# A change to a kernel

A Trainium2 kernel in raw Bass. Each change is traced through the code before it is run; then its result is given, and at the end why.

## The inputs

From the reference program:

~~~python
D_MODEL = 1024
BATCH = 1
SEQ = 256
DEPTH = 1
GRID_W = 64
CTX_LEN = 256
ATT_HEADS = 8
ATT_KV_HEADS = 2
ATT_GROUP = ATT_HEADS // ATT_KV_HEADS
ATT_HEAD_DIM = 64
ATT_WIDTH = ATT_HEADS * ATT_HEAD_DIM
ATT_KV_WIDTH = ATT_KV_HEADS * ATT_HEAD_DIM
WINDOW = 128
BLOCK = 128
ROPE_BASE = 10000.0
HG_WIDTH = D_MODEL // 2
HG_EXPAND = 128
HG_HEADS = HG_WIDTH // HG_EXPAND
CHUNK = 64
D_FF = 2816
N_MOD = 9
IN_WIDTH = ATT_WIDTH + 2 * ATT_KV_WIDTH + 5 * HG_WIDTH + 2 * D_MODEL
EPS = 1e-6
NEG_INF = -1e30
DEPTH_2 = 2
Q_BLOCK = 128
NEG_INF_2 = -1e30
LN_EPS = 1e-5
RMS_EPS = 1e-6
MLA_HEADS = 4
MLA_Q_RANK = 256
MLA_KV_RANK = 128
MLA_NOPE = 64
MLA_ROPE = 32
MLA_V = 64
ROPE_THETA = 10000.0
SB_HEADS = 4
SB_DIM = 64
SW_Q_HEADS = 8
SW_KV_HEADS = 2
SW_DIM = 64
SW_WINDOW = 128
DF_HEADS = 4
DF_DIM = 32
DF_VDIM = 2 * DF_DIM
A_WIDTH = MLA_HEADS * MLA_V
B_WIDTH = SB_HEADS * SB_DIM
C_WIDTH = SW_Q_HEADS * SW_DIM
D_WIDTH = DF_HEADS * DF_VDIM
N_BRANCH = 4
N_EXPERTS = 32
TOP_K = 2
def setup_inputs(seed=0):
    out = dict(first_inputs(seed))
    for name, value in second_inputs(seed + 1).items():
        if name != "x":
            out[name + "_2"] = value
    return out
def setup_inputs(seed=0):
    import zlib
    import numpy as np
    out = dict(_drawn_inputs(seed))
    spreads = {}
    factors = {'norm_pre': 3.391,
     'norm_post': 3.667,
     'attn_sink': 8.0,
     'hgrn_lb_fwd': 4.74,
     'hgrn_lb_bwd': 3.657,
     'hgrn_norm': 4.477,
     'mla_q_norm_2': 8.0,
     'mla_kv_norm_2': 8.0,
     'sw_sinks_2': 7.076,
     'df_lq1_2': 5.989,
     'df_lk1_2': 4.456,
     'df_lq2_2': 8.0,
     'df_lk2_2': 8.0,
     'df_subln_2': 8.0,
     'b_gate_2': 8.0,
     'ln1_b_2': 2.895,
     'ln2_b_2': 3.519}
    for name, (base, spread) in spreads.items():
        noise = np.random.default_rng([zlib.crc32(name.encode()), seed]).standard_normal(out[name].shape)
        drawn = base * np.exp(spread * noise) if base else spread * noise
        out[name] = __import__('jax').numpy.asarray(drawn.astype(out[name].dtype))
    for name, factor in factors.items():
        out[name] = (out[name] * factor).astype(out[name].dtype)
    return out
~~~

## The kernel

This version passes the check below. Parts that the changes do not touch are left out, as marked.

~~~python
import itertools
from collections import namedtuple
from contextlib import ExitStack
import concourse.bass as bass
import numpy as np
from concourse import mybir
P = 128
D = 1024
KD = D // P
T = 256
D_FF = 2816
FT = D_FF // P
EPS = 1e-6
LN_EPS = 1e-5
BANK = 512
# ... lines 16 to 24 left out
EXPERTS, GROUPS, PER_GROUP, D_EXPERT = 32, 8, 4, 256
SLOTS_AT = (0, 256, 384, 512, 576, 640, 704, 768)
N_SLOTS = 800
# ... lines 28 to 33 stand in the diff
BRANCH_TILES = (2, 2, 4, 2)
HALF = 2048
DENSE = [("c", 0, 4 * 416), ("c", 1, 4 * 416), ("sbqk", 0, HALF), ("sbqk", 1, HALF), ("v", 0, 4 * 384), ("v", 1, 4 * 384),
# ... lines 37 to 40 left out
N_DENSE = len(DENSE)
# ... lines 42 to 47 left out
COLS = {}
# ... lines 49 to 59 left out
    def take(self, *banks):
        jobs = []
        for b in banks:
            jobs.append((b, self.used[b]))
            self.used[b] += 1
        return jobs
class Units:
# ... lines 67 to 69 left out
    def add(self, n, dmas=1):
        first = len(self.dmas)
# ... lines 72 to 76 left out
EARLY_ADA = 4
# ... lines 78 to 82 left out
        for _ in range(2):
# ... lines 84 to 88 left out
    for what, n in (("in", 11), ("out", 6)):
# ... lines 90 to 92 left out
def unit_width(unit):
    what, _, i = unit
    return 2048 if (what, i) == ("out", 5) or (what, i) == ("mix", 3) else 4096
Hidden = namedtuple("Hidden", "rank step station size ins outs first last")
def expert_order():
# ... lines 98 to 101 left out
    def whole(rank, e):
        ins, outs = (add("in", rank, e, 0),), (add("out", rank, e, 0),)
        for station in ((0, 1) if rank == 0 else (rank + 1,)):
            hidden.append(Hidden(rank, e, station, P, ins, outs, e == 0, e == PER_GROUP - 1))
    def pair(rank, j):
        ins, outs = tuple(add("in", rank, j, part) for part in range(2)), (add("out", rank, j, 0),)
# ... lines 108 to 116 left out
    ins, outs = [], []
# ... lines 118 to 171 left out
def build_program(nc, io, stop=None):
# ... lines 173 to 182 left out
    tt = nc.vector.tensor_tensor
# ... lines 184 to 186 left out
    with ExitStack() as ctx:
        def sb(name, shape, dt=fp32):
            return ctx.enter_context(nc.sbuf_tensor(name, shape, dt))
        def sem(name):
            return ctx.enter_context(nc.semaphore(name))
        with ExitStack() as raw:
            ring = raw.enter_context(nc.sbuf_tensor("ring", [P, 4, 4096], fp32))
            X = raw.enter_context(nc.sbuf_tensor("X", [P, 4, D], fp32))
            G = raw.enter_context(nc.sbuf_tensor("G", [P, 4, D], fp32))
        with ExitStack() as raw:
            raw.enter_context(nc.sbuf_tensor("below_x_hi", [P, 4 * 4096 + 4 * D], fp32))
# ... lines 198 to 205 stand in the diff
        masks = sb("masks", [P, 4, 2 * T])
        reset = masks[:, 0, :]
        window = masks[:, 1:3, :]
        causal = masks[:, 0, :].rearrange("p (t n) -> p t n", t=2)
        slide_gap = masks[:, 1, :].rearrange("p (t n) -> p t n", t=2)
# ... lines 211 to 219 stand in the diff
        lbs = sb("lbs", [P, 2, 2, 4])
        lbt = sb("lbt", [P, 3, 8])
# ... lines 222 to 256 left out
        with ExitStack() as shared:
            HT = shared.enter_context(nc.sbuf_tensor("HT", [P, KD, 2 * T], fp32))
            arena = shared.enter_context(nc.sbuf_tensor("arena", [P, 20992], fp32))
        with ExitStack() as shared:
            HT_LO = shared.enter_context(nc.sbuf_tensor("HT_LO", [P, KD, 2 * T], fp32r))
            HID_LO = shared.enter_context(nc.sbuf_tensor("HID_LO", [P, FT, 2 * T], fp32r))
            HT_HI = shared.enter_context(nc.sbuf_tensor("HT_HI", [P, KD, 2 * T], fp32r))
# ... lines 264 to 277 stand in the diff
            if len(dims) == 1:
                return v
            names = "abcd"[:len(dims)]
            return v.rearrange(f"p ({' '.join(names)}) -> p {' '.join(names)}", **dict(zip(names, dims)))
        PS = [ctx.enter_context(nc.psum_tensor(f"bank{b}", [P, BANK], fp32)) for b in range(8)]
        bank_full = [sem(f"bank_full{b}") for b in range(8)]
# ... lines 284 to 334 left out
        consts2_loaded = sem("consts2_loaded")
        angle_ready = sem("angle_ready")
# ... lines 337 to 342 stand in the diff
        x_split = sem("x_split")
        merged2_rounded = sem("merged2_rounded")
# ... lines 345 to 363 left out
        moe_loaded = [sem(f"moe_loaded{s}") for s in range(RING2)]
        moe_free = [sem(f"moe_free{s}") for s in range(RING2)]
# ... lines 366 to 376 left out
        def acquire(eng, job):
            bank, use = job
            if not (isinstance(use, int) and use == 0):
                eng.wait_ge(bank_free[bank], use)
            return PS[bank]
        def filled(eng, job):
            bank, use = job
            eng.wait_ge(bank_full[bank], use + 1)
            return PS[bank]
# ... lines 386 to 388 left out
        def full(job):
            return bank_full[job[0]], 1
        def free(job):
            return bank_free[job[0]], 1
# ... lines 393 to 396 left out
        for _ in EARLY:
            units.add(1)
        U_LAYERS = len(EARLY)
        UNIT = {unit: u for u, unit in enumerate(EARLY)}
# ... lines 401 to 427 left out
        def piece(n=1):
# ... lines 429 to 471 left out
        for _ in range(LAYERS):
            units.add(N_DENSE)
        before_layers = list(jobs.used)
        J_C = jobs.take(4, 5)
        J_CT = jobs.take(6, 7)
        J_SBQK = jobs.take(0, 1)
        J_VTOK = jobs.take(2, 3)
# ... lines 479 to 493 left out
        for n, (kind, _) in enumerate((("mla", 0), ("mla", 1), ("sw", 0), ("sw", 1), ("df", 0), ("df", 1))):
# ... lines 495 to 525 left out
        MOE_UNITS, HIDDEN = expert_order()
        N_UNITS, N_HIDDEN = len(MOE_UNITS), len(HIDDEN)
        SLOT_UNITS = [len(range(s, N_UNITS, RING2)) for s in range(RING2)]
# ... lines 529 to 531 left out
        J_UP, J_TURN, J_DOWN, J_SCATTER = [], [], {}, {}
# ... lines 533 to 554 left out
        for station, t, half in LAST_SCATTER:
# ... lines 556 to 563 left out
        FREED, free_counts = [], [0] * RING2
        for u in range(N_UNITS):
            n = up_uses.get(u, out_uses.get(u))
            if u in up_uses and u == HIDDEN[n].ins[-1]:
                FREED.append(("full", J_UP[n]))
            elif u in out_uses and HIDDEN[n].last:
                FREED.append(("full", J_DOWN[HIDDEN[n].station][1]))
# ... lines 571 to 576 stand in the diff
            return bank, L * LAYER_USES[bank] + use
        def loaded(eng, u):
            eng.wait_ge(slot_loaded[u % 4], units.loaded(u))
# ... lines 580 to 584 left out
        def released(eng, u):
            if u >= 4:
                what, n, i = EARLY[u - 4]
                if frees(u - 4):
                    eng.wait_ge(slot_free[u % 4], frees_until(u - 4))
                else:
                    eng.wait_ge(*HALF_DONE[n][2 * i + 1 if what == "in" else min(FT + 2 * i + 1, FF_HALVES - 1)])
# ... lines 592 to 601 left out
        def dense_unit(L, what, i=0):
# ... lines 603 to 605 left out
        MOE_SLOTS = [(U_LAYERS + N_DENSE + s) % 4 for s in range(4)]
# ... lines 607 to 614 left out
        for L in range(LAYERS):
# ... lines 616 to 626 left out
                    job = dict(sbqk=J_SBQK, swq=J_SWQ, swk=J_SWK, dfv=J_DFV, dfqk=J_DFQK, gate=J_G2)[what][i]
                DENSE_DONE[L, n] = last_of(L, job) if job else next_free(dense_unit(L, what, i) % 4)
# ... lines 629 to 634 stand in the diff
        SC = region(20736, KD, 32)
        MASK_F = region(8192, 15, P)
# ... lines 637 to 669 left out
        def col(name, i=0, n=1):
            first = COLS[name][0] + i
# ... lines 672 to 714 left out
        SB_E, SB_L = PB
        MERGED2 = region(11264, KD, T)
# ... lines 717 to 723 stand in the diff
        PAIR = region(1280, 16, 8)
        GROUP = region(1408, 16)
# ... lines 726 to 729 left out
        RANK = region(2048, 16, 4)
        GW = region(2176, 2, EXPERTS + PER_GROUP)
# ... lines 732 to 748 left out
        OUT_HEADS = dict(mla=4, sw=8, df=4)
        SCALE = dict(mla=MLA_DIM ** -0.5, sw=HD ** -0.5, df=32.0 ** -0.5)
# ... lines 751 to 756 stand in the diff
            return sum(MAPS[kind] for kind, _ in SOFT[:n])
        N_MAPS, N_PAIRS = maps_before(6), probs_before(6)
        @block.sync
        def _(sp):
            def load(u, dst, src, g=0):
                sp.dma_start(dst, src).then_inc(slot_loaded[u % 4], 16)
# ... lines 763 to 765 left out
            def early(first, n):
# ... lines 767 to 770 left out
            def const(dst, src):
                sp.dma_start(dst, src).then_inc(late_loaded, 16)
            sp.dma_start(X[:, 0:2, :], io["x"].rearrange("(t p) n -> p t n", p=P)).then_inc(tokens_loaded, 16)
            sp.dma_start(X[:, 2:4, :], io["ctx"].rearrange("(t p) n -> p t n", p=P)).then_inc(tokens_loaded, 16)
# ... lines 775 to 790 left out
            first = EARLY_ADA + 1
            early(first, UNIT["out", 1, 4] - first)
            sp.wait_ge(*HALF_DONE[1][FT - 1])
            for n in range(3):
                sp.dma_start(NORM_POST[:, n, :], io["norm_post"][n, :].partition_broadcast(P)).then_inc(norm_post_loaded, 16)
            first = UNIT["out", 1, 4]
            early(first, U_LAYERS - first)
            for L in range(LAYERS):
                def dense(first, n):
                    for i in range(first, first + n):
                        u, width = U_LAYERS + L * N_DENSE + i, DENSE[i][2]
                        if i >= 4:
                            sp.wait_ge(*DENSE_DONE[L, i - 4])
                        elif L:
                            sp.wait_ge(*MOE_DONE[L - 1, u % 4])
                        else:
                            sp.wait_ge(slot_free[u % 4], frees_until(u - 4))
# ... lines 808 to 810 left out
                sp.wait_ge(layer_start, L + 1)
                dense(DENSE_AT["br", 0], N_DENSE - DENSE_AT["br", 0])
                sp.wait_ge(x_ready, 8)
                sp.wait_ge(order_ready, L + 1)
                firsts = {}
                for u, (what, rank, step, part) in enumerate(MOE_UNITS):
# ... lines 817 to 819 left out
                    if u < 4:
                        sp.wait_ge(*DENSE_DONE[L, N_DENSE - 4 + s])
                    elif u == 4:
                        sp.wait_ge(ln_done, L * 4 + 2)
                    elif u == 5:
                        sp.wait_ge(bank_full[J_GATHER2[-1][0]], at(L, J_GATHER2[-1])[1] + 1)
# ... lines 826 to 836 stand in the diff
                        e, count, width = 2 * step, 2, 4 * BANK if what == "in" else 2 * D
                    elif what == "in":
                        e, count, width = 0, 4, 2 * BANK
# ... lines 840 to 845 left out
                    sp.dma_start(dst, src.rearrange("(e p) n -> p e n", p=P)).then_inc(moe_loaded[s], 16)
            for t in range(2):
                sp.wait_ge(ln_done, 4 * LAYERS - 1 + t)
                sp.dma_start(io["out"][t * P:(t + 1) * P, :], X[:, t, :]).then_inc(out_stored, 16)
            sp.wait_ge(out_stored, 16 * 2)
        @block.scalar
        def _(se):
            def const(dst, src):
                se.dma_start(dst, src).then_inc(consts_loaded, 16)
            se.dma_start(cols[:, :], io["cols"]).then_inc(cols_loaded, 16)
# ... lines 856 to 1019 left out
            for b in range(2):
# ... lines 1021 to 1033 left out
                act(OT[:, :, b * P:b * P + P], cat(J_OT[b], 4, P), ACT.Copy).then_inc(*free(J_OT[b]))
# ... lines 1035 to 1057 left out
            def rounds(L, *units_of):
                for n in units_of:
                    u, width = U_LAYERS + L * N_DENSE + n, DENSE[n][2]
                    loaded(se, u)
                    act(ring_lo[:, u % 4, HALF:HALF + width], ring[:, u % 4, 0:width], ACT.Copy).then_inc(unit_rounded, 1)
# ... lines 1063 to 1065 left out
            for i in range(4):
                filled(se, J_XT[i])
                t, k = i // 2, 4 * (i % 2)
                act(X_HI[:, k:k + 4, t * P:t * P + P], cat(J_XT[i], 4, P), ACT.Copy).then_inc(x_hi_ready, 1)
            for L in range(LAYERS):
                se.wait_ge(layer_start, L + 1)
                se.dma_start(W_UQ, io["l_w_uq"][bass.ds(L * C_Q, C_Q), :].rearrange("(k p) n -> p k n", p=P)).then_inc(layer_loaded, 16)
                se.dma_start(W_UKV, io["l_w_ukv"][bass.ds(L * C_KV, C_KV), :]).then_inc(layer_loaded, 16)
# ... lines 1074 to 1081 stand in the diff
                def normed_features(J):
                    for i in range(4):
                        filled(se, at(L, J[i]))
# ... lines 1085 to 1099 left out
                for t in range(2):
# ... lines 1101 to 1103 left out
                    act(SWV[:, t, :], ps[:, 256:384], ACT.Copy).then_inc(*free(J_VTOK[t]))
# ... lines 1105 to 1184 left out
                for i in range(4):
                    se.wait_ge(merged2_ready, L * 4 + i + 1)
                    act(MERGED2_HI[:, 2 * i:2 * i + 2, :], MERGED2[:, 2 * i:2 * i + 2, :], ACT.Copy).then_inc(merged2_rounded, 1)
# ... lines 1188 to 1191 left out
                se.dma_start(IOTA[:, :], io["iota"].partition_broadcast(P)).then_inc(iota_loaded, 16)
                for t, i in ((0, 0), (0, 1), (1, 1)):
# ... lines 1194 to 1199 left out
                    if i:
                        act(X_PARTS[:, 0, t, :], X[:, t, :], ACT.Copy).then_inc(x_rounded, 1)
# ... lines 1202 to 1206 left out
                def beside(n):
                    if n == 0:
                        for k in range(1, KD, 2):
                            scaled(TOKENS[:, k, BANK:], J_GATHER2[k], k, N_SLOTS - BANK)
                    if n == 1:
                        for i in range(5):
# ... lines 1213 to 1227 stand in the diff
                            ps = filled(se, at(L, job))
                            if half == 0 and n > FIRST_DONE:
                                filled(se, at(L, J_SCATTER[BEFORE[DOWN_DONE[n]], 1, 1]))
                            act(DOWN_PARTS[:, 0, half * BANK:half * BANK + BANK], ps[:, :], ACT.Copy).then_inc(down_rounded, 1)
# ... lines 1232 to 1234 left out
        def _(po):
# ... lines 1236 to 1307 left out
        def _(ve):
# ... lines 1309 to 1382 left out
            def split_features(n, tiles, J, after=lambda k: None):
# ... lines 1384 to 1391 left out
                def subtract(k):
# ... lines 1393 to 1529 left out
            def pairs_of(d, li):
# ... lines 1531 to 1533 left out
                first, second = (k, q) if d == 0 else (q, k)
# ... lines 1535 to 1732 left out
            for i in range(4):
                t, k = i // 2, 4 * (i % 2)
                ve.wait_ge(x_hi_ready, i + 1)
                own = slice(t * P, t * P + P)
# ... lines 1737 to 1740 left out
            for L in range(LAYERS):
# ... lines 1742 to 1802 left out
                for g in range(2):
                    for half in range(2):
                        last = ts(SWKZ[:, 2 * g + half, :], ps[:, g * T:(g + 1) * T], col("halves", half), None, ALU.mult)
                last.then_inc(*free(J_SWK[0]))
                if L:
                    residual()
                subtracts(L, 11, 12, 13)
                ps = full_at(J_DFQK[1])
                for m in range(8):
                    last = ts(DFKZ[:, m, :], ps[:, m // 4 * T:(m // 4 + 1) * T], col("quarters", m % 4), None, ALU.mult)
                last.then_inc(*free(J_DFQK[1]))
# ... lines 1814 to 1842 left out
                copy(th[:, 0, :], PS[J_SBO[0][0]][:, :]).then_inc(*free(J_SBO[0]))
# ... lines 1844 to 2055 left out
                def expert_weights():
# ... lines 2057 to 2069 left out
                    rank = RANK.rearrange("p (t g) e -> p t (g e)", t=2)
# ... lines 2071 to 2077 left out
                    own = GW[:, :, 0:EXPERTS].rearrange("p t (g e) -> p t e g", e=PER_GROUP)
# ... lines 2079 to 2112 left out
                for c in (slice(0, BANK), slice(BANK, PLACE_COLS)):
                    if c.start:
                        expert_weights()
# ... lines 2116 to 2122 stand in the diff
                    if k % 4 == 0:
                        stt(X[:, t, :], X[:, t, :], ALPHA, G[:, 0, :], ALU.mult, ALU.mult)
                    else:
                        ve.drain()
                        stt(X[:, t, :], G[:, 1, :], ALPHA, X[:, t, :], ALU.mult, ALU.add).then_inc(ln_done, 1)
# ... lines 2128 to 2136 left out
                ve.drain()
                def add(station, t, half):
                    cut = slice(half * BANK, half * BANK + BANK)
# ... lines 2140 to 2147 stand in the diff
                        elif h.size == 64:
                            by = GATE_OF[:, h.rank - 3, h.step:h.step + 1]
                        else:
                            by = GATE_OF4
                        ve.wait_ge(moe_th_ready, L * N_HIDDEN + n + 1)
                        stt(tmp[:, n % 2, 0:T], th[:, n % 2, 0:T], 1.0, ps[:, 0:T], ALU.add, ALU.mult)
                        ve.drain()
                        stt(HIDG[:, n % 2, :], tmp[:, n % 2, 0:T], by, ps[:, T:2 * T],
                            ALU.mult, ALU.mult).then_inc(*free(J_UP[n]))
# ... lines 2157 to 2162 stand in the diff
                        add(*step)
                    if DOWN_DONE[n] is not None:
                        for half in range(2):
                            job = J_DOWN[DOWN_DONE[n]][half]
                            ve.wait_ge(down_rounded, L * (2 * STATIONS) + 2 * FINISHED.index(DOWN_DONE[n]) + half + 1)
                            cut = slice(half * BANK, half * BANK + BANK)
                            tt(DOWN_PARTS[:, 1, cut], PS[job[0]][:, :], DOWN_PARTS[:, 0, cut], ALU.subtract).then_inc(*free(job))
                for station, t, half in LAST_SCATTER:
                    add(station, t, half)
                    statistics(t, half)
                    if half:
                        variance(t)
# ... lines 2175 to 2180 stand in the diff
                        tt(X[:, t, :], X[:, t, :], G[:, 3, :], ALU.add).then_inc(ln_done, 1)
                if L < LAYERS - 1:
                    normalise_tokens(1, 1)
                    normed_features(J_XT3)
                else:
                    ve.drain()
                    residual([0])
                    normalise_tokens(1, 1)
                    ve.drain()
                    residual([1])
        @block.tensor
        def _(pe):
            def ada_rows(u):
                w = loaded(pe, U_ADA[u]).rearrange("p (k n) -> p k n", k=KD)
                pe.drain()
# ... lines 2196 to 2247 left out
            def three(out, x_hi, x_lo, w_hi, w_lo, start, stop, tokens_first=False):
                for n, (x, w) in enumerate(((x_hi, w_hi), (x_lo, w_hi), (x_hi, w_lo))):
                    a, b = (x, w) if tokens_first else (w, x)
                    last = mm(out, a, b, start=start and n == 0, stop=stop and n == 2)
                return last
            def ffn_in(n, J, width, after=lambda h: None):
                for h in range(FT):
                    pe.wait_ge(half_split, halves_before(n, h) + 1)
                    u, cut = half_of(n, h)
                    w_hi = W_HI[:, h % 2, :].rearrange("p (a k n) -> p a k n", a=2, k=KD)
                    w_lo = ring_lo[:, u % 4, cut].rearrange("p (a k n) -> p a k n", a=2, k=KD)
# ... lines 2259 to 2268 left out
            def ffn_out(n, J, tiles, after=lambda m, done: None):
# ... lines 2270 to 2275 left out
                for m, some in steps:
                    pe.wait_ge(half_split, halves_before(n, FT + m) + 1)
                    u, cut = half_of(n, FT + m)
                    w_hi = W_HI[:, m % 2, :].rearrange("p (f n) -> p f n", f=2)
                    w_lo = ring_lo[:, u % 4, cut].rearrange("p (f n) -> p f n", f=2)
                    for t in some:
                        own = slice(t * P, t * P + P)
# ... lines 2283 to 2516 left out
            for L in range(LAYERS):
                def take(job):
                    return acquire(pe, at(L, job))
                def taken(job):
                    emptied(pe, at(L, job))
# ... lines 2522 to 2540 left out
                def tokens(out, w, t, c0, n, src=None, kn=KD, k0=0):
                    for k in range(kn):
                        lhs = HT[:, k, t * P:t * P + P] if src is None else src[:, k, t * P:t * P + P]
                        last = mm(out, lhs, w[:, k0 + k, c0:c0 + n], start=k == 0, stop=k == kn - 1)
                    return last
                def features(job, what, i):
                    w_hi, w_lo = split_unit(what, i, KD, 256)
# ... lines 2548 to 2554 left out
                def tokens_half(outs, what, i, width, x_hi, x_lo, jobs=None, ready=None):
                    w_hi, w_lo = split_unit(what, i, 4, width)
                    for t in range(2):
                        own = slice(t * P, t * P + P)
# ... lines 2559 to 2568 left out
                outs = [take(J_C[t])[:, 0:416] for t in range(2)]
# ... lines 2570 to 2592 left out
                outs = [take(J_VTOK[t])[:, 0:384] for t in range(2)]
# ... lines 2594 to 2608 left out
                w_hi, w_lo = split_unit("dfv", 0, KD, 256)
                for t in range(2):
                    own = slice(t * P, t * P + P)
# ... lines 2612 to 2687 left out
                def outputs(n):
                    kind, b = SOFT[n]
                    side, heads = n % 2, OUT_HEADS[kind]
                    step = 2 if kind == "df" else 1
# ... lines 2692 to 2768 left out
                for half in range(2):
                    own = J_OUT2[2 * half:2 * half + 2]
                    outs = [take(own[t])[:, :] for t in range(2)]
# ... lines 2772 to 2774 left out
                    else:
                        halves = [split_unit("out", 2 + i, 4, BANK) for i in range(2)]
                        for t in range(2):
                            cut = slice(t * P, t * P + P)
                            for k in range(KD):
                                w_hi, w_lo = halves[k // 4]
# ... lines 2781 to 2825 left out
                gather(J_GATHER, 0, BANK)
                def weights(u):
                    pe.wait_ge(moe_loaded[u % RING2], L * (16 * SLOT_UNITS[u % RING2]) + 16 * (u // RING2 + 1))
                    return RING[u % RING2]
# ... lines 2830 to 2836 stand in the diff
                        pe.drain()
                    ps = take(J_UP[n]) if part == 0 else PS[J_UP[n][0]]
                    ins = h.ins if tiles == 1 else h.ins[part * tiles // 2:(part + 1) * tiles // 2]
                    for i, u in enumerate(ins):
# ... lines 2841 to 2843 left out
                        for k in range(k0, k0 + ks):
                            for a in range(tiles):
                                lhs = TOKENS[:, k, slots:slots + h.size]
# ... lines 2847 to 2854 left out
                    if part == 1:
                        last.then_inc(*full(J_UP[n]))
                    if tiles > 1:
                        pe.drain()
                def four_part(i):
# ... lines 2860 to 2870 left out
                    else:
                        last.then_inc(*full(J_UP[FOUR]))
                    pe.drain()
                def turn(n):
                    if n == FOUR:
                        taken(J_UP[n])
                    ps = take(J_TURN[n])
                    for f in range(2):
# ... lines 2879 to 2884 stand in the diff
                        pe.drain()
                    w = [weights(u)[:, 0:(2 if tiles > 1 else 1) * 2 * D].rearrange("p (e f n) -> p e f n", f=2, n=D) for u in h.outs]
                    taken(J_TURN[n])
                    for half in range(2):
                        job = J_DOWN[h.station][half]
                        ps = take(job) if h.first else PS[job[0]]
                        cut = slice(half * BANK, half * BANK + BANK)
# ... lines 2892 to 2898 stand in the diff
                                else:
                                    last = mm(ps[q:q + h.size, :], lhs, w[a // 2][:, a % 2, f, cut], start=start, stop=stop,
# ... lines 2901 to 2914 left out
                def give_back(used):
                    for u in used:
                        if u >= N_UNITS - RING2 and u % RING2 < 4:
                            pe.drain().then_inc(slot_free[MOE_SLOTS[u % RING2]], 1)
# ... lines 2919 to 2971 left out
def early_weights(a):
# ... lines 2973 to 2977 left out
    for what, n, i in early_units():
# ... lines 2979 to 2984 left out
        elif what == "mix":
            name = MIX[i]
            first = IN1[name[:2] if name.endswith("2") else name] + (BANK if name.endswith("2") else 0)
# ... lines 2988 to 3000 left out
        part = lambda name, n, first=0: w[:, IN2[name] + first:IN2[name] + first + n]
# ... lines 3002 to 3005 left out
        for what, i, width in DENSE:
# ... lines 3007 to 3018 left out
def kernel(**inputs):
# ... lines 3020 to 3050 left out
    io = {n: nc.dram_tensor(f"in_{n}", v.shape, mybir.dt.from_np(v.dtype), kind="ExternalInput").ap()
          for n, v in data.items()}
    io["out"] = nc.dram_tensor("out", (T, D), mybir.dt.float32, kind="ExternalOutput").ap()
# ... lines 3054 to 3056 left out
~~~

## The check

Each version is built for the chip and then run in the instruction-level simulator with its race detector on. The run must end, and the outputs must be finite and agree with the reference within bounds. A version can fail by a data race, a semaphore race, a deadlock, NaN or inf, wrong values, a read of memory that it has not written, or a refusal by the build. The simulator fills memory that was never written with NaN and refuses most reads of bytes that still belong to an earlier tile.

## Change 1, to the kernel above

~~~diff
--- before.py
+++ after.py
@@ -28,6 +28,7 @@
 PLACE_COLS = N_SLOTS + 5 * P
 STATIONS = 9
 RING2 = 7
+SPLIT_RANKS = (0, 1, 2)
 MLA_HEADS, MLA_DIM = 4, 96
 IN2_WIDTH = 2720
 IN2 = dict(c=0, sbqk=416, sbv=928, swq=1184, swk=1696, swv=1824, dfqk=1952, dfv=2464)
@@ -198,8 +199,10 @@
             X_HI = raw.enter_context(nc.sbuf_tensor("X_HI", [P, KD, T], fp32r))
         ring_lo = sb("ring_lo", [P, 4, 4096], fp32r)
         sb("x_tokens", [P, 2, D])
-        slot_xg = sb("slot_xg", [P, 4096])
-        sb("ln2_rows", [P, 2, D])
+        with ExitStack() as raw:
+            slot_xg = raw.enter_context(nc.sbuf_tensor("slot_xg", [P, 4096], fp32))
+        slot_xg_lo = sb("slot_xg_lo", [P, 4096], fp32r)
+        IN_HI12 = sb("IN_HI12", [P, 2, D], fp32r)
         cols = sb("cols", [P, N_COLS])
         ident = sb("ident", [P, P])
         pair_mask = sb("pair_mask", [P, 2 * len(LEVELS) + 1, P], u8)
@@ -211,9 +214,13 @@
         causal_gap = masks[:, 2, :].rearrange("p (t n) -> p t n", t=2)
         sb_mask = masks[:, 3, :].rearrange("p (t n) -> p t n", t=2)
         rope1 = sb("rope1", [P, 2, 2, 32])
-        th = sb("th", [P, 2, BANK])
-        tmp = sb("tmp", [P, 2, BANK])
-        junk = sb("junk", [P, BANK])
+        with ExitStack() as raw:
+            th = raw.enter_context(nc.sbuf_tensor("th", [P, 2, BANK], fp32))
+            tmp = raw.enter_context(nc.sbuf_tensor("tmp", [P, 2, BANK], fp32))
+            junk = raw.enter_context(nc.sbuf_tensor("junk", [P, BANK], fp32))
+        th_parts = sb("th_parts", [P, 2, BANK], fp32r)
+        tmp_parts = sb("tmp_parts", [P, 2, BANK], fp32r)
+        junk_part = sb("junk_part", [P, BANK], fp32r)
         sc = sb("sc", [P, KD, 2])
         mod = sb("mod", [P, 9, KD, 2])
         gain = sb("gain", [P, 3, KD, 2])
@@ -264,14 +271,24 @@
             W_HI = shared.enter_context(nc.sbuf_tensor("W_HI", [P, 2, 2048], fp32r))
             HID_HI = shared.enter_context(nc.sbuf_tensor("HID_HI", [P, 2, 2 * T], fp32r))
         X_PARTS = sb("X_PARTS", [P, 2, 2, D], fp32r)
-        sb("experts_arena", [P, 2816])
-        TOKENS = sb("TOKENS", [P, KD, N_SLOTS])
+        sb("hidg_arena", [P, 2 * T])
+        HIDT_PARTS = sb("HIDT_PARTS", [P, 2, T], fp32r)
+        IN_HI3 = sb("IN_HI3", [P, D], fp32r)
+        OUT_HI3 = sb("OUT_HI3", [P, BANK], fp32r)
+        sb("gates_arena", [P, 256])
+        with ExitStack() as raw:
+            TOKENS = raw.enter_context(nc.sbuf_tensor("TOKENS", [P, KD, N_SLOTS], fp32))
+        TOKENS_LO = sb("TOKENS_LO", [P, KD, N_SLOTS], fp32r)
         PLACE_T = sb("PLACE_T", [P, STATIONS, T], fp32r)
         DOWN_PARTS = sb("DOWN_PARTS", [P, 2, D], fp32r)
         with ExitStack() as early:
             PLACE = early.enter_context(nc.sbuf_tensor("PLACE", [P, 2, PLACE_COLS], fp32r))
             IOTA = early.enter_context(nc.sbuf_tensor("IOTA", [P, PLACE_COLS], fp32))
-        slot4 = sb("slot4", [P, 4096])
+        with ExitStack() as raw:
+            slot4 = raw.enter_context(nc.sbuf_tensor("slot4", [P, 4096], fp32))
+        slot4_lo = sb("slot4_lo", [P, 4096], fp32r)
+        TOK_HI = sb("TOK_HI", [P, KD, T], fp32r)
+        IN_HI0 = sb("IN_HI0", [P, D], fp32r)
         def region(start, *dims):
             n = int(np.prod(dims))
             v = arena[:, start:start + n]
@@ -337,6 +354,13 @@
         rope2_ready = sem("rope2_ready")
         layer_loaded = sem("layer_loaded")
         rows_loaded = sem("rows_loaded")
+        rows2_loaded = sem("rows2_loaded")
+        tokens_rounded = sem("tokens_rounded")
+        tokens_split = sem("tokens_split")
+        expert_rounded = sem("expert_rounded")
+        expert_split = sem("expert_split")
+        up_half_done = sem("up_half_done")
+        hidt_rounded = sem("hidt_rounded")
         unit_rounded = sem("unit_rounded")
         unit_split = sem("unit_split")
         x_hi_ready = sem("x_hi_ready")
@@ -571,6 +595,25 @@
             else:
                 free_counts[u % RING2] += 1
                 FREED.append(("free", free_counts[u % RING2]))
+        SPLIT_STEP = [h.size == P and h.rank in SPLIT_RANKS and (h.rank, h.step) != (0, 0) for h in HIDDEN]
+        EXPERT_STARTS = [n for n in range(N_HIDDEN) if SPLIT_STEP[n] and HIDDEN[n].ins != HIDDEN[n - 1].ins]
+        EXPERT_ENDS = [n for n in range(N_HIDDEN) if SPLIT_STEP[n] and (n + 1 == N_HIDDEN or HIDDEN[n].ins != HIDDEN[n + 1].ins)]
+        TOKENS_AT = {}
+        for r in SPLIT_RANKS:
+            first = next(n for n in EXPERT_STARTS if HIDDEN[n].rank == r)
+            TOKENS_AT.setdefault(1 if r == 0 else next(n for n in EXPERT_STARTS if HIDDEN[n].rank == 1) - 2, []).append(r)
+        BEFORE_TANH, AFTER_TANH = [[] for _ in HIDDEN], [[] for _ in HIDDEN]
+        for x, n in enumerate(EXPERT_STARTS):
+            early = 2 if SPLIT_STEP[n - 1] else 0
+            BEFORE_TANH[n - 1] += [(x, "in", q) for q in range(early)]
+            AFTER_TANH[n - 1] = [(x, "in", q) for q in range(early, 4)] + AFTER_TANH[n - 1]
+            AFTER_TANH[n] += [(x, "out", q) for q in range(4)]
+        PIECE_NUMBER = {}
+        for n in range(N_HIDDEN):
+            for piece in BEFORE_TANH[n] + AFTER_TANH[n]:
+                PIECE_NUMBER[piece] = len(PIECE_NUMBER)
+        N_PIECES, N_SPLIT_STEPS = len(PIECE_NUMBER), sum(SPLIT_STEP)
+        EXPERT_OF = {n: x for x, (a, b) in enumerate(zip(EXPERT_STARTS, EXPERT_ENDS)) for n in range(a, b + 1)}
         LAYER_USES = [n - m for n, m in zip(jobs.used, before_layers)]
         def at(L, job):
             bank, use = job
@@ -629,6 +672,10 @@
             for s in range(4):
                 MOE_DONE[L, MOE_SLOTS[s]] = next_free(MOE_SLOTS[s])
         RING = [ring[:, s, :] for s in MOE_SLOTS] + [slot_xg[:, :], HT[:, :, :].rearrange("p k n -> p (k n)"), slot4[:, :]]
+        RING_LO = [ring_lo[:, s, :] for s in MOE_SLOTS] + [slot_xg_lo[:, :], HT_LO[:, :, :].rearrange("p k n -> p (k n)"), slot4_lo[:, :]]
+        IN_HI = [IN_HI0[:, :], IN_HI12[:, 0, :], IN_HI12[:, 1, :], IN_HI3[:, :]]
+        by_two = lambda v: v.rearrange("p (a n) -> p a n", a=2)
+        OUT_HI = [by_two(junk_part[:, :]), th_parts[:, :, T:], tmp_parts[:, :, T:], by_two(OUT_HI3[:, :])]
         XN = region(0, 4, D)
         NORM_POST = HT[:, 0:6, :].rearrange("p (n a) b -> p n (a b)", n=3)
         PICK_ROW = region(20480, 2, P)
@@ -717,7 +764,7 @@
         MERGED2_LO, MERGED2_HI = [HT_HI[:, :, :].rearrange("p k n -> p (k n)")[:, i * HALF:(i + 1) * HALF]
                                   .rearrange("p (k n) -> p k n", k=KD) for i in range(2)]
         HIDG = region(0, 2, T)
-        HIDT = region(512, 2, T)
+        HIDT = region(512, T)
         ROUTE = region(1024, 64)
         LOGITS = region(2816, T)
         BIASED = region(1152, 16, 4)
@@ -751,6 +798,27 @@
         BRANCH = dict(mla=0, sb=1, sw=2, df=3)
         def gate_part(i):
             return X[:, 2 + i // 2, i % 2 * BANK:i % 2 * BANK + BANK].rearrange("p (a n) -> p a n", a=2)
+        def piece_parts(piece):
+            x, what, q = piece
+            h = HIDDEN[EXPERT_STARTS[x]]
+            s = (h.ins if what == "in" else h.outs)[0] % RING2
+            if what == "in":
+                cut = slice(q * D, (q + 1) * D)
+                return RING[s][:, cut], IN_HI[q], RING_LO[s][:, cut]
+            cut = slice(q % 2 * D + q // 2 * BANK, q % 2 * D + q // 2 * BANK + BANK)
+            return by_two(RING[s][:, cut]), OUT_HI[q], by_two(RING_LO[s][:, cut])
+        def token_parts(r):
+            own = slice(0, T) if r == 0 else slice((r - 1) * P, r * P)
+            cut = slice(SLOTS_AT[r], SLOTS_AT[r] + (T if r == 0 else P))
+            return TOKENS[:, :, cut], TOK_HI[:, :, own], TOKENS_LO[:, :, cut]
+        def unit_loaded(eng, L, u):
+            eng.wait_ge(moe_loaded[u % RING2], L * (16 * SLOT_UNITS[u % RING2]) + 16 * (u // RING2 + 1))
+        def unit_freed(eng, L, u):
+            how, until = FREED[u]
+            if how == "free":
+                eng.wait_ge(moe_free[u % RING2], L * free_counts[u % RING2] + until)
+            else:
+                eng.wait_ge(bank_full[until[0]], at(L, until)[1] + 1)
         def probs_before(n):
             return sum(OUT_HEADS[kind] // 2 for kind, _ in SOFT[:n])
         def maps_before(n):
@@ -826,11 +894,7 @@
                     elif u == 6:
                         sp.wait_ge(bank_full[J_PT2[4][0]], at(L, J_PT2[4])[1] + 1)
                     else:
-                        how, until = FREED[u - RING2]
-                        if how == "free":
-                            sp.wait_ge(moe_free[s], L * free_counts[s] + until)
-                        else:
-                            sp.wait_ge(bank_full[until[0]], at(L, until)[1] + 1)
+                        unit_freed(sp, L, u - RING2)
                     if rank < 3:
                         e, count, width = step, 1, KD * BANK if what == "in" else 2 * D
                     elif rank < 7:
@@ -1074,8 +1138,11 @@
                 def load_rows():
                     if L:
                         se.wait_ge(ln_done, 4 * L)
-                    for i, n in enumerate(("ln1_g", "ln1_b", "ln2_g", "ln2_b")):
+                    for i, n in enumerate(("ln1_g", "ln1_b")):
                         se.dma_start(G[:, i, :], io[n][bass.ds(L, 1), :].partition_broadcast(P)).then_inc(rows_loaded, 16)
+                def load_rows2():
+                    for i, n in enumerate(("ln2_g", "ln2_b")):
+                        se.dma_start(G[:, 2 + i, :], io[n][bass.ds(L, 1), :].partition_broadcast(P)).then_inc(rows2_loaded, 16)
                 def evac(dst, job, src=None, func=ACT.Copy, **kw):
                     filled(se, at(L, job))
                     act(dst, src if src is not None else PS[job[0]][:, :], func, **kw).then_inc(*free(job))
@@ -1213,15 +1280,45 @@
                             stations = 2 if i < 4 else 1
                             evac(PLACE_T[:, 2 * i:2 * i + stations, :], J_PT2[i],
                                  PS[J_PT2[i][0]][:, 0:stations * T].rearrange("p (s n) -> p s n", s=stations))
+                def round_tokens(r):
+                    x, x_hi, _ = token_parts(r)
+                    act(x_hi, x, ACT.Copy).then_inc(tokens_rounded, 1)
+                def round_piece(piece):
+                    x, what, q = piece
+                    h = HIDDEN[EXPERT_STARTS[x]]
+                    unit_loaded(se, L, (h.ins if what == "in" else h.outs)[0])
+                    if x:
+                        last_use = EXPERT_ENDS[x - 1]
+                        if what == "out":
+                            unit_freed(se, L, HIDDEN[last_use].outs[0])
+                        elif q < 2:
+                            se.wait_ge(up_half_done, L * N_SPLIT_STEPS + sum(SPLIT_STEP[:last_use + 1]))
+                        else:
+                            filled(se, at(L, J_UP[last_use]))
+                    w, w_hi, _ = piece_parts(piece)
+                    act(w_hi, w, ACT.Copy).then_inc(expert_rounded, 1)
                 for n in range(N_HIDDEN + 1):
-                    if n:
-                        evac(HIDT[:, (n - 1) % 2, :], J_TURN[n - 1], PS[J_TURN[n - 1][0]][:, 0:T])
+                    if n and SPLIT_STEP[n - 1]:
+                        filled(se, at(L, J_TURN[n - 1]))
+                        act(HIDT_PARTS[:, 0, :], PS[J_TURN[n - 1][0]][:, 0:T], ACT.Copy).then_inc(hidt_rounded, 1)
+                    elif n:
+                        evac(HIDT, J_TURN[n - 1], PS[J_TURN[n - 1][0]][:, 0:T])
+                    if n < N_HIDDEN:
+                        for piece in BEFORE_TANH[n]:
+                            round_piece(piece)
                     if n >= N_HIDDEN - 1 and L < LAYERS - 1:
                         rounds(L + 1, n - (N_HIDDEN - 1))
                     if n < N_HIDDEN:
                         ps = filled(se, at(L, J_UP[n]))
                         act(th[:, n % 2, 0:T], ps[:, 0:T], ACT.Tanh, scale=0.5).then_inc(moe_th_ready, 1)
                     beside(n)
+                    for r in TOKENS_AT.get(n, ()):
+                        round_tokens(r)
+                    if n < N_HIDDEN:
+                        for piece in AFTER_TANH[n]:
+                            round_piece(piece)
+                    if n == EXPERT_ENDS[-1]:
+                        load_rows2()
                     if DOWN_DONE[n] is not None:
                         for half in range(2):
                             job = J_DOWN[DOWN_DONE[n]][half]
@@ -2116,7 +2213,7 @@
                     for t in range(2):
                         last = ts(PLACE[:, t, c], IOTA[:, c], SLOT[:, t:t + 1], None, ALU.is_equal)
                     last.then_inc(places_ready, 1)
-                ve.wait_ge(rows_loaded, L * 64 + 64)
+                ve.wait_ge(rows_loaded, L * 32 + 32)
                 for k in range(0, KD, 2):
                     scaled(TOKENS[:, k, 0:BANK], J_GATHER[k], k, BANK)
                     t = k // 4
@@ -2140,8 +2237,22 @@
                     job = J_SCATTER[station, t, half]
                     full_at(job)
                     tt(X[:, t, cut], X[:, t, cut], PS[job[0]][:, :], ALU.add).then_inc(*free(job))
+                def subtract_tokens(r):
+                    ve.wait_ge(tokens_rounded, L * len(SPLIT_RANKS) + SPLIT_RANKS.index(r) + 1)
+                    x, x_hi, x_lo = token_parts(r)
+                    tt(x_lo, x, x_hi, ALU.subtract).then_inc(tokens_split, 1)
+                def subtract_piece(piece):
+                    ve.wait_ge(expert_rounded, L * N_PIECES + PIECE_NUMBER[piece] + 1)
+                    w, w_hi, w_lo = piece_parts(piece)
+                    tt(w_lo, w, w_hi, ALU.subtract).then_inc(expert_split, 1)
                 for n in range(N_HIDDEN + 1):
+                    if n and SPLIT_STEP[n - 1]:
+                        ve.wait_ge(hidt_rounded, L * N_SPLIT_STEPS + sum(SPLIT_STEP[:n]))
+                        tt(HIDT_PARTS[:, 1, :], PS[J_TURN[n - 1][0]][:, 0:T], HIDT_PARTS[:, 0, :],
+                           ALU.subtract).then_inc(*free(J_TURN[n - 1]))
                     if n < N_HIDDEN:
+                        for piece in BEFORE_TANH[n]:
+                            subtract_piece(piece)
                         h, ps = HIDDEN[n], PS[J_UP[n][0]]
                         if h.size == P:
                             by = GATES[:, h.station, h.step:h.step + 1]
@@ -2157,6 +2268,11 @@
                     if n == 0:
                         for k in range(0, KD, 2):
                             scaled(TOKENS[:, k, BANK:], J_GATHER2[k], k, N_SLOTS - BANK)
+                    for r in TOKENS_AT.get(n, ()):
+                        subtract_tokens(r)
+                    if n < N_HIDDEN:
+                        for piece in AFTER_TANH[n]:
+                            subtract_piece(piece)
                     if n == N_HIDDEN and L < LAYERS - 1:
                         subtracts(L + 1, 0, 1)
                     for step in SCATTERS[n]:
@@ -2175,6 +2291,7 @@
                     if (t, half) == (1, 0):
                         normalise_tokens(0, 1)
                 def residual(own=range(2)):
+                    ve.wait_ge(rows2_loaded, L * 32 + 32)
                     for t in own:
                         tt(X[:, t, :], X[:, t, :], G[:, 2, :], ALU.mult)
                         ve.drain()
@@ -2830,7 +2947,40 @@
                 def freed(u, last):
                     if FREED[u][0] == "free":
                         last.then_inc(moe_free[u % RING2], 1)
+                def pieces_ready(n, what, q):
+                    pe.wait_ge(expert_split, L * N_PIECES + PIECE_NUMBER[EXPERT_OF[n], what, q] + 1)
+                    return piece_parts((EXPERT_OF[n], what, q))[1:]
+                def split_up(n, part):
+                    h = HIDDEN[n]
+                    own = slice((h.station if h.rank == 0 else h.rank - 1) * P, (h.station + 1 if h.rank == 0 else h.rank) * P)
+                    slots = slice(SLOTS_AT[h.rank] + (P if h.station == 1 else 0), SLOTS_AT[h.rank] + (2 * P if h.station == 1 else P))
+                    pe.wait_ge(tokens_split, L * len(SPLIT_RANKS) + SPLIT_RANKS.index(h.rank) + 1)
+                    ps = take(J_UP[n]) if part == 0 else PS[J_UP[n][0]]
+                    for q in (2 * part, 2 * part + 1):
+                        w_hi, w_lo = pieces_ready(n, "in", q)
+                        for a in range(2):
+                            k, cut = 2 * q + a, slice(a * BANK, a * BANK + BANK)
+                            last = three(ps[:, :], TOK_HI[:, k, own], TOKENS_LO[:, k, slots], w_hi[:, cut], w_lo[:, cut],
+                                         k == 0, k == KD - 1, tokens_first=True)
+                    last.then_inc(*(full(J_UP[n]) if part else (up_half_done, 1)))
+                def split_down(n):
+                    h = HIDDEN[n]
+                    taken(J_TURN[n])
+                    for half in range(2):
+                        job = J_DOWN[h.station][half]
+                        ps = take(job) if h.first else PS[job[0]]
+                        for f in range(2):
+                            w_hi, w_lo = pieces_ready(n, "out", 2 * half + f)
+                            cut = slice(f * P, f * P + P)
+                            last = three(by_two(ps[:, :]), HIDT_PARTS[:, 0, cut], HIDT_PARTS[:, 1, cut], w_hi, w_lo,
+                                         h.first and f == 0, h.last and f == 1, tokens_first=True)
+                        if h.last:
+                            last.then_inc(*full(job))
+                    if not h.last and h.station != 0:
+                        freed(h.outs[-1], last)
                 def up(n, part):
+                    if SPLIT_STEP[n]:
+                        return split_up(n, part)
                     h = HIDDEN[n]
                     tiles, slots = P // h.size, SLOTS_AT[h.rank] + (P if h.station == 1 else 0)
                     if tiles > 1:
@@ -2879,6 +3029,8 @@
                         last = tr(ps[:, f * P:f * P + P], HIDG[:, n % 2, f * P:f * P + P], ident[:, :])
                     last.then_inc(*full(J_TURN[n]))
                 def down(n):
+                    if SPLIT_STEP[n]:
+                        return split_down(n)
                     h = HIDDEN[n]
                     tiles = P // h.size
                     if tiles > 1:
@@ -2892,7 +3044,7 @@
                         for f in range(2):
                             for a in range(tiles):
                                 q = a * h.size
-                                lhs = HIDT[:, n % 2, f * P + q:f * P + q + h.size]
+                                lhs = HIDT[:, f * P + q:f * P + q + h.size]
                                 start, stop = h.first and f == 0, h.last and f == 1
                                 if tiles == 1:
                                     last = mm(ps[:, :], lhs, w[0][:, 0, f, cut], start=start, stop=stop)
~~~

### Trace

1. The hunks in order.
 - SPLIT_RANKS names ranks 0, 1 and 2.
 - slot_xg and slot_xg_lo share bytes; IN_HI12 takes the place of ln2_rows.
 - th, tmp and junk get fp32r twins.
 - experts_arena is cut into five parts. TOKENS gets a twin. slot4 gets a twin, and TOK_HI and IN_HI0 follow it.
 - Seven semaphores are added.
 - Tables of steps and pieces are added: SPLIT_STEP, EXPERT_STARTS, EXPERT_ENDS, TOKENS_AT, PIECE_NUMBER.
 - RING_LO, IN_HI and OUT_HI are added. HIDT becomes one [P, T] buffer.
 - Helpers are added for pieces, tokens, unit loads and frees; the sync hunk uses unit_freed.
 - ACT: load_rows loads two rows, load_rows2 the other two. ACT rounds tokens, pieces and the turned hidden.
 - DVE: the rows_loaded threshold becomes `L * 32 + 32`; subtracts are added; residual gains `ve.wait_ge(rows2_loaded, L * 32 + 32)`.
 - PE: split_up and split_down are added, and down reads the single HIDT.

2. Aliasing under IN_HI12. The first scope lays out ring (16384 words), X (4096) and G (4096). After it closes, ring_lo takes 0..16384, x_tokens 16384..18432, slot_xg 18432..22528 and IN_HI12 22528..24576. G begins at 20480, so IN_HI12 is exactly G[:, 2:4, :]. Hence the two ln2 rows must arrive after the experts, which is what load_rows2 is for.

3. Arena sum: hidg 512 + HIDT_PARTS 512 + IN_HI3 1024 + OUT_HI3 512 + gates 256 = 2816 words, as before. The tail grows: the early scope is 2880 + 1440 = 4320 words, and slot4 + TOK_HI + IN_HI0 is 4096 + 2048 + 1024 = 7168. That adds 2848 words, 11392 bytes per partition. Some allocations are left out, so the total cannot be formed.

4. Could TOK_HI overwrite live IOTA bytes? TOK_HI is at 4096..6144 of the tail and IOTA at 2880..4320. IOTA is read by DVE to build PLACE. Round_tokens runs first at n = 1, after `ps = filled(se, at(L, J_UP[n]))`, which needs gathered tokens and therefore PLACE. PLACE itself ends at 2880, below TOK_HI. Closed by that dependency.

5. Pieces. Rank 0 step 0 is not split and covers n = 0, 1. The first start is n = 4, with early = 0 because SPLIT_STEP[3] is false, so all four "in" pieces fall in AFTER_TANH[3] and "out" pieces in AFTER_TANH[4]. At the start n = 17, BEFORE_TANH[16] has q = 0, 1 and AFTER_TANH[16] has q = 2, 3. For q < 2 ACT waits up_half_done for step 16, and for q >= 2 it waits for J_UP[16]. On PE, IN_HI[0] and IN_HI[1] are read only by part 0, and DVE's subtracts of them came before through expert_split, so both reuses are covered. ACT and DVE walk the lists in the same order, and PIECE_NUMBER numbers them in that order. The counts per layer agree.

6. Is the load into G[:, 2:4] ordered after the readers of IN_HI12? `if n == EXPERT_ENDS[-1]: load_rows2()` stands after ACT has waited for J_UP[n] full. PE has then finished its last reads, and DVE's subtracts came before through expert_split. No gap appears.

7. HIDT in one buffer: ACT writes it for step n after J_TURN[n] is full. It is safe if down(n-1) precedes turn(n) on PE; matmuls complete in program order by the Trainium skill's PSUM page. The PE driver loop is left out, so that order is not shown.

8. rows_loaded: two DMAs of 16 per layer give 32 then 64, and DVE waits `L * 32 + 32`. These agree. rows2_loaded also gains 32 per layer, late in ACT's expert loop: it reaches 32 in layer 0 and 64 in layer 1.

9. Which layer does residual wait for? `def residual(own=range(2))` is in the body of `for L in range(LAYERS)` in the DVE function. At the end of a layer that is not the last, the code calls only `normalise_tokens(1, 1)` and `normed_features(J_XT3)`, not residual. The deferred call is earlier in the next trip: `if L: residual()`, after the J_SWK work. At L = 1 that call runs the function object made in trip 0, but L inside it is a closure over the loop variable, read at call time. L is then 1.

10. Numbers: the deferred call emits a wait for rows2_loaded >= 1 * 32 + 32 = 64. At this point only layer 0's load_rows2 has run, so the value is 32. The old residual had no use of L in its printed body, so late binding did not matter there.

11. Can ACT still reach the second load_rows2? In layer 1 it stands at n == EXPERT_ENDS[-1] of the expert loop. Before it, ACT waits for J_UP full. PE's split_up waits for tokens_split and expert_split, which DVE increments only after this residual. Even sooner, load_rows of layer 1 waits ln_done >= 4, and its last two increments come from the blocked residual: `tt(X[:, t, :], X[:, t, :], G[:, 3, :], ALU.add).then_inc(ln_done, 1)`. DVE waits for ACT and ACT waits for DVE.

12. Does the second trip exist? DEPTH_2 = 2, and the code branches on `L < LAYERS - 1` and `if L:`; LAYERS itself is on a left-out line. With two layers the cycle is met on every schedule. For the last layer's calls, `residual([0])` at L = 1 would be right at 64, but is never reached.

13. Weighing: aliasing, piece counts and buffer reuse held where the lines are printed; the space total and PE order stay open. The late-bound wait is certain and independent of timing. The forecast is that layer 0 runs its experts and DVE then stops in layer 1 on rows2_loaded, stuck at 32 against 64.

Verdict before the run: it deadlocks (chance of passing: 4 in 100).

### Result

The version deadlocked.

~~~text
DeadlockException: Deadlock detected!
simulate(): machine quiescent with 16 timeline(s) still parked — deadlock:
  core 0 I-15428: parked on SemWait { wait: SyncWait { sync_type: semaphore, id: 185, ant_name: Some("unit_split"), wait_mode: sem_ge_imm, wait_value: Some(44), wait_reg: None }, receive_overhead_ns: 12 }
  core 0 I-2754: parked on SemWait { wait: SyncWait { sync_type: semaphore, id: 106, ant_name: Some("bank_full6"), wait_mode: sem_ge_imm, wait_value: Some(75), wait_reg: None }, receive_overhead_ns: 8 }
  core 0 I-3561: parked on SemWait { wait: SyncWait { sync_type: semaphore, id: 194, ant_name: Some("df_squares_ready"), wait_mode: sem_ge_imm, wait_value: Some(3), wait_reg: None }, receive_overhead_ns: 35 }
[cut]
~~~

## Trying a fix

Steps 9 to 11 found it. The cut message omits `rows2_loaded`; its parked waits, `unit_split` 44, `bank_full6` 75 and `df_squares_ready` 3, likely follow from DVE stopping in the deferred `residual()`, before `subtracts(L, 11, 12, 13)`. The repair must bind the layer when `residual` is defined.

~~~diff
--- before.py
+++ after.py
@@ -2291,6 +2291,6 @@
                     if (t, half) == (1, 0):
                         normalise_tokens(0, 1)
-                def residual(own=range(2)):
-                    ve.wait_ge(rows2_loaded, L * 32 + 32)
+                def residual(own=range(2), layer=L):
+                    ve.wait_ge(rows2_loaded, layer * 32 + 32)
                     for t in own:
                         tt(X[:, t, :], X[:, t, :], G[:, 2, :], ALU.mult)
~~~

The deferred call keeps `layer` 0 and waits for 32, which layer 0's two loads supply. The final calls use the new definition, with `layer` 1, and wait for 64, supplied by then. Layer 1's increments come after the deferred wait, so no semaphore race arises. The remaining risk is that layer 1 or the end exposes a hidden fault in the reused buffers or wrong values; the space total is already accepted by the build. Passing is likely. Chance of passing: 85 in 100.

The patched version passed the check.

The run confirms that the deferred wait is met, that layer 1 finishes and that the outputs agree; the patched version was not run on a chip. The patch cures the fault. "The repair must bind the layer when `residual` is defined" is too strong: a layer passed at each call also serves. The link from the parked waits to `residual()` is a guess at left-out lines, marked likely.

## Why change 1 failed

Python reads a closure's loop variable when the function is called, so a per-layer threshold in a deferred function must be bound to its own layer. Before the change the DVE waited `L * 64 + 64` on `rows_loaded` in the layer's own trip, for all four rows, and the printed `residual` did not use `L`. A chip would hang too: the Trainium skill's page on debugging hangs lists unsatisfiable semaphore waits as a cause.

The trace in hindsight. The forecast was right. Steps 9 and 10 decided it, and step 11 closed the cycle.

Those three steps hold. So do the recounts: `IN_HI12` at 22528..24576 is `G[:, 2:4, :]`, and the tail grows by 7168 - 4320 = 2848 words or 11392 bytes.

Step 12 rested on the left-out value of `LAYERS`, step 5 partly on the left-out `expert_order`, and step 7 left PE order open.

The build ran, so the space doubt of step 3 is settled. The patched version passes with the same buffers and pieces, which settles steps 5 and 7 for the simulator only.

To carry over. When a wait with a per-layer threshold is added to a nested function that reads the loop variable as a closure and whose call is deferred to the next loop trip, compute the threshold with the loop variable's value at the call, and check that none of the increments needed to reach it depends on work that the waiting engine does only after that wait.
